# A change to a kernel

A Trainium2 kernel in Tile. Each change is traced through the code before it is run; then its result is given, and at the end why.

## The inputs

From the reference program:

~~~python
D_MODEL = 2048
BATCH = 1
SEQ = 256
DEPTH = 1
D_MIX = D_MODEL
CONV_CH = D_MIX // 4
CONV_WIDTH = 31
MLSTM_HEADS = 4
MLSTM_DH = D_MIX // 8
MLSTM_CH = MLSTM_HEADS * MLSTM_DH
QK_CONV_WIDTH = 4
MLSTM_CHUNK = 128
GM_GROUPS = 4
GM_CH = D_MIX // 4
GM_GROUP_CH = GM_CH // GM_GROUPS
GM_CHUNK = 128
D_FF = 4 * D_MODEL
EPS = 1e-6
IN_SIZES = (CONV_CH, CONV_CH,
            MLSTM_CH, MLSTM_CH, MLSTM_CH, MLSTM_CH,
            MLSTM_HEADS, MLSTM_HEADS,
            GM_CH, GM_CH)
N_IN = sum(IN_SIZES)
IN_SPLITS = tuple(int(s) for s in np.cumsum(IN_SIZES)[:-1])
kernel_name = "hybrid_conv_mlstm_gmlp_trunk"
_first_inputs = setup_inputs
_narrow_inputs = setup_inputs
~~~

The reference program's inputs, by name, type and shape:

~~~text
x: float32 [1, 256, 2048]
ln_mix_g: float32 [1, 2048]
w_in: float32 [1, 2048, 6152]
conv_w: float32 [1, 31, 512]
conv_b: float32 [1, 512]
conv_norm_g: float32 [1, 512]
conv_norm_b: float32 [1, 512]
qk_conv_w: float32 [1, 4, 2048]
qk_conv_b: float32 [1, 2048]
igate_b: float32 [1, 4]
fgate_b: float32 [1, 4]
mlstm_norm_g: float32 [1, 1024]
gm_norm_g: float32 [1, 512]
gm_norm_b: float32 [1, 512]
gm_w: float32 [1, 4, 128, 128]
gm_b: float32 [1, 4, 128]
w_out: float32 [1, 2048, 2048]
ln_mlp_g: float32 [1, 2048]
w_up: float32 [1, 2048, 8192]
w_down: float32 [1, 8192, 2048]
final_g: float32 [2048]
~~~

## The kernel

This version passes the check below.

~~~python
from contextlib import ExitStack
import concourse.bass as bass
import concourse.tile as tile
from concourse import mybir
from concourse.masks import make_identity
from concourse._compat import with_exitstack
F32 = mybir.dt.float32
F32R = mybir.dt.float32r
AF = mybir.ActivationFunctionType
ALU = mybir.AluOpType
PSUM = bass.MemoryType.PSUM
P = 128
T = 256
D = 2048
NK = D // P
NH = 4
DH = 256
NG = 4
CONVW = 31
QKW = 4
DFF = 8192
NQ = 4
EPS = 1e-6
RAW_BUFS, W_BUFS = 3, 5
SPLIT_AHEAD, DMA_AHEAD = 4, 10
UNITS = 2
TAIL = 4
HP = 200
ET = mybir.EngineType
IN_ORDER = [ET.Pool]
WARM = 12
UW = 2048 // UNITS
C_LNG = 0
C_CW = C_LNG + NK
C_CB = C_CW + 4 * CONVW
C_CNG = C_CB + 4
C_CNB = C_CNG + 4
C_QKW = C_CNB + 4
C_QKB = C_QKW + 16 * QKW
C_GMB = C_QKB + 16
C_LMG = C_GMB + NG
C_GB = C_LMG + NK
NCOL = C_GB + 1
R_MNG, R_GNG, R_GNB, R_FG = 0, 1024, 1536, 2048
NROW = 4096
@with_exitstack
def trunk(ctx: ExitStack, tc: tile.TileContext, x, xt, w_t, w_n, w_o, w_u, w_d, gw, gm_w, cols, rows, out):
    nc = tc.nc
    const = ctx.enter_context(tc.tile_pool(name="const", bufs=1))
    big = ctx.enter_context(tc.tile_pool(name="big", bufs=1))
    wpool = ctx.enter_context(tc.tile_pool(name="wpool", bufs=W_BUFS))
    work = ctx.enter_context(tc.tile_pool(name="work", bufs=1))
    two = ctx.enter_context(tc.tile_pool(name="two", bufs=2))
    small = ctx.enter_context(tc.tile_pool(name="small", bufs=1))
    acc = ctx.enter_context(tc.tile_pool(name="acc", bufs=2, space=PSUM))
    misc = ctx.enter_context(tc.tile_pool(name="misc", bufs=4, space=PSUM))
    ctx.enter_context(tc.manual_schedule(engines=set(IN_ORDER)))
    def mps(name):
        return misc.tile([P, 512], F32, tag="mps", name=name)
    pieces = [w_n[i] for i in range(8)]
    pieces += [w_t[i] for i in range(16)]
    pieces += [w_n[i] for i in range(8, 32)]
    pieces += [w_o[i] for i in range(16)]
    for q in range(NQ):
        pieces += [w_u[q * 16 + i] for i in range(16)]
        pieces += [w_d[q * 16 + i] for i in range(16)]
    raws, his, los = {}, {}, {}
    state = {"dma": 0, "split": 0, "later": {}}
    n_units = len(pieces) * UNITS
    def load_piece():
        j = state["dma"]
        state["dma"] += 1
        raw = wpool.tile([P, 2048], F32, tag="raw", name=f"raw{j}", bufs=RAW_BUFS)
        if j == 0:
            for i in range(4):
                if i % 2 == 0:
                    nc.sync.dma_start(xs4[:, i:i + 2, :], xt3[:, i:i + 2, :])
                nc.sync.dma_start(raw[:, i * 512:(i + 1) * 512], pieces[j][:, i * 512:(i + 1) * 512])
        elif j < 4:
            for i in range(2):
                k = 4 * j + 2 * i
                nc.sync.dma_start(xs4[:, k:k + 2, :], xt3[:, k:k + 2, :])
                nc.sync.dma_start(raw[:, i * 1024:(i + 1) * 1024], pieces[j][:, i * 1024:(i + 1) * 1024])
        else:
            nc.sync.dma_start(raw, pieces[j])
            if j == 4:
                nc.sync.dma_start(graw, gw)
                for t in range(2):
                    nc.sync.dma_start(xf[:, t], x[t * P:(t + 1) * P])
        raws[j] = raw
    def x_prep(k):
        g = colv[:, C_LNG + k:C_LNG + k + 1]
        nc.scalar.mul(xg[:, k, 0, :], xs4[:, k, :], g)
        nc.vector.scalar_tensor_tensor(out=xg[:, k, 1, :], in0=xs4[:, k, :], scalar=g,
                                       in1=xg[:, k, 0, :].bitcast(F32), op0=ALU.mult, op1=ALU.subtract)
    def split_unit():
        h = state["split"]
        state["split"] += 1
        parts = 1
        if h < 4 * UNITS:
            kn = 4 // UNITS
            for k in range(h * kn, (h + 1) * kn):
                x_prep(k)
            parts = 2 if h == 0 else 1
        raw = raws[h // UNITS][:, h % UNITS * UW:(h % UNITS + 1) * UW]
        hi = wpool.tile([P, UW], F32R, tag="hi", name=f"hi{h}")
        lo = wpool.tile([P, UW], F32R, tag="lo", name=f"lo{h}")
        n = UW // parts
        for i in range(parts):
            s = slice(i * n, (i + 1) * n)
            nc.scalar.copy(hi[:, s], raw[:, s])
            nc.vector.tensor_tensor(out=lo[:, s], in0=raw[:, s], in1=hi[:, s].bitcast(F32), op=ALU.subtract)
        his[h], los[h] = hi, lo
        if h % UNITS == UNITS - 1:
            raws.pop(h // UNITS)
    def advance(h):
        while state["dma"] * UNITS <= h + DMA_AHEAD and state["dma"] < len(pieces):
            load_piece()
        while state["split"] <= h + SPLIT_AHEAD and state["split"] < n_units:
            with tc.high_priority(HP):
                split_unit()
        for fn in state["later"].pop(h, []):
            fn()
    def later(h, fn):
        state["later"].setdefault(h, []).append(fn)
    xg = big.tile([P, NK, 2, T], F32R, tag="A", name="xg")
    scr = big.tile([P, 8192], F32, tag="B", name="scr")
    xts = scr[:, 0:4096].rearrange("p (k t) -> p k t", k=NK)
    qkT = scr[:, 0:4096].rearrange("p (k t) -> p k t", k=NK)
    colv = const.tile([P, NCOL], F32, name="colv")
    ident = const.tile([P, P], F32, name="ident")
    ones = const.tile([P, P], F32, name="ones")
    warm = const.tile([P, 8], F32, name="warm")
    nc.vector.memset(ones, 1.0)
    nc.vector.memset(warm, 1.0)
    nc.scalar.mul(warm, warm, 1.0)
    wps = mps("warm")
    for i in range(WARM):
        nc.tensor.matmul(wps[:, 0:P], lhsT=ones, rhs=ones, start=True, stop=True)
    make_identity(nc, ident)
    nhalf = const.tile([P, 8], F32, name="nhalf")
    nc.gpsimd.memset(nhalf, -0.5)
    gh = work.tile([P, NK, 100], F32R, tag="V", name="gh")
    graw = small.tile([P, NK, 8], F32, name="graw")
    nc.gpsimd.memset(gh.bitcast(F32), 0.0)
    xf = work.tile([P, 2, D], F32, tag="X", name="xf")
    nc.sync.dma_start(colv, cols)
    xt3 = xt.rearrange("p (k t) -> p k t", k=NK)
    xs4 = scr[:, 4096:8192].rearrange("p (k t) -> p k t", k=NK)
    cmask = const.tile([P, P], F32, name="cmask")
    nc.gpsimd.memset(cmask, 0.0)
    nc.gpsimd.affine_select(out=cmask, in_=cmask, pattern=[[1, P]], compare_op=ALU.is_ge, fill=1e30,
                            base=0, channel_multiplier=-1)
    selr = const.tile([36, NH, P], F32, name="selr")
    nc.gpsimd.memset(selr, 1.0)
    nc.gpsimd.affine_select(out=selr[0:32], in_=selr[0:32], pattern=[[1, NH], [0, P]], compare_op=ALU.is_equal,
                            fill=0.0, base=0, channel_multiplier=-1)
    nc.gpsimd.affine_select(out=selr[32:36], in_=selr[32:36], pattern=[[1, NH], [0, P]], compare_op=ALU.is_equal,
                            fill=0.0, base=0, channel_multiplier=-1)
    sel = const.tile([36, NH, P], F32R, name="sel")
    nc.gpsimd.tensor_copy(sel, selr)
    mr = const.tile([36, T], F32R, name="mr")
    nc.gpsimd.memset(mr.bitcast(F32), 0.0)
    wct = const.tile([P, NG, P], F32, name="wct")
    rowv = const.tile([P, 2048], F32, name="rowv")
    def rsqrt_cols(dst, src, n):
        nc.gpsimd.tensor_tensor(out=dst, in0=src, in1=nhalf[:, 0:n], op=ALU.pow)
    def diag_broadcast(dst, col2, name):
        dps = mps(name)
        for t in range(2):
            dg = two.tile([P, P], F32, tag="dg", name=f"{name}_dg{t}")
            nc.vector.tensor_scalar(out=dg, in0=ident, scalar1=col2[:, t:t + 1], scalar2=None, op0=ALU.mult)
            nc.tensor.matmul(dps[:, t * P:(t + 1) * P], lhsT=ones, rhs=dg, start=True, stop=True)
        nc.vector.tensor_copy(dst, dps[:, 0:T])
    def mm_t(pt, act, j, i):
        for h in range((j + i) * UNITS, (j + i + 1) * UNITS):
            advance(h)
            kn = NK // UNITS
            hi = his.pop(h).rearrange("p (k n) -> p k n", k=kn)
            lo = los.pop(h).rearrange("p (k n) -> p k n", k=kn)
            for kk in range(kn):
                k = h % UNITS * kn + kk
                a = dict(lhsT=hi[:, kk, :], rhs=act[:, k, :, :])
                b = dict(lhsT=lo[:, kk, :], rhs=act[:, k, 0, :])
                if k < NK - 1:
                    nc.tensor.matmul(pt[:, i, :], start=(k == 0), stop=False, **a)
                    nc.tensor.matmul(pt[:, i, 0:T], start=False, stop=False, **b)
                else:
                    nc.tensor.matmul(pt[:, i, 0:T], start=False, stop=False, **b)
                    nc.tensor.matmul(pt[:, i, :], start=False, stop=True, **a)
    def mm_n(pt, act, j, tail=0):
        kn = 4 // UNITS
        n = 4 * UNITS
        if not isinstance(pt, list):
            pt = [pt[:, 0, :], pt[:, 1, :]]
        def one(i, t, kk):
            hi = his[j * UNITS + i].rearrange("p (k n) -> p k n", k=kn)
            lo = los[j * UNITS + i].rearrange("p (k n) -> p k n", k=kn)
            k = i * kn + kk
            xh, xl = (act[:, k, s, t * P:(t + 1) * P] for s in range(2))
            nc.tensor.matmul(pt[t], lhsT=xh, rhs=hi[:, kk, :], start=(k == 0), stop=False)
            nc.tensor.matmul(pt[t], lhsT=xh, rhs=lo[:, kk, :], start=False, stop=False)
            nc.tensor.matmul(pt[t], lhsT=xl, rhs=hi[:, kk, :], start=False, stop=(k == NK - 1))
        for i in range(n - tail):
            advance(j * UNITS + i)
            for kk in range(kn):
                for t in range(2):
                    one(i, t, kk)
        if tail:
            advance(j * UNITS + n - 1)
            for t in range(2):
                for i in range(n - tail, n):
                    for kk in range(kn):
                        one(i, t, kk)
        for i in range(n):
            his.pop(j * UNITS + i)
            los.pop(j * UNITS + i)
    def acc_tile(name):
        return acc.tile([P, 2, 512], F32, tag="acc", name=name)
    sg = work.tile([P, 2, 512], F32, tag="sg", name="sg")
    pt = acc_tile("cg")
    mm_n(pt, xg, 0)
    for o_ in (0, 4):
        nc.scalar.copy(gh[:, :, o_ * 8:o_ * 8 + 4], graw[:, :, o_:o_ + 4])
        nc.vector.tensor_tensor(out=gh[:, :, 64 + o_ * 8:68 + o_ * 8], in0=graw[:, :, o_:o_ + 4],
                                in1=gh[:, :, o_ * 8:o_ * 8 + 4].bitcast(F32), op=ALU.subtract)
    gps = mps("gps")
    for k in range(NK):
        nc.tensor.matmul(gps[0:100, :], lhsT=gh[:, k, :], rhs=xg[:, k, :, :], start=(k == 0), stop=(k == NK - 1))
    rstd = const.tile([P, 2], F32, name="rstd")
    r1 = const.tile([P, T], F32, name="r1")
    ss = small.tile([P, 2], F32, name="ss")
    ss4 = small.tile([P, 2, 2], F32, name="ss4")
    for t in range(2):
        for i in range(2):
            junk = work.tile([P, D // 2], F32, tag="gv", name=f"junk{t}{i}")
            nc.scalar.activation(junk, xf[:, t, i * (D // 2):(i + 1) * (D // 2)], AF.Square,
                                 accum_out=ss4[:, t, i:i + 1])
    nc.vector.tensor_reduce(out=ss, in_=ss4, op=ALU.add, axis=mybir.AxisListType.X)
    nc.vector.tensor_scalar(out=ss, in0=ss, scalar1=1.0 / D, scalar2=EPS, op0=ALU.mult, op1=ALU.add)
    rsqrt_cols(rstd, ss, 2)
    diag_broadcast(r1, rstd, "r1ps")
    for t in range(2):
        nc.scalar.activation(sg[:, t, :], pt[:, t, :], AF.Sigmoid, scale=rstd[:, t:t + 1])
    pt = acc_tile("cv")
    mm_n(pt, xg, 4)
    for t in range(2):
        nc.vector.scalar_tensor_tensor(out=sg[:, t, :], in0=pt[:, t, :], scalar=rstd[:, t:t + 1], in1=sg[:, t, :],
                                       op0=ALU.mult, op1=ALU.mult)
    aT = work.tile([P, 4, CONVW - 1 + T], F32, tag="aT", name="aT")
    nc.gpsimd.memset(aT[:, :, 0:CONVW - 1], 0.0)
    for cp in range(2):
        ap_ = mps(f"aTp{cp}")
        for i in range(2):
            for t in range(2):
                c = 2 * cp + i
                nc.tensor.transpose(out=ap_[:, i * T + t * P:i * T + (t + 1) * P], in_=sg[:, t, c * P:(c + 1) * P],
                                    identity=ident)
        nc.scalar.copy(aT[:, 2 * cp:2 * cp + 2, CONVW - 1:], ap_.rearrange("p (c t) -> p c t", c=2))
    cvo = work.tile([P, 4, T], F32, tag="cvo", name="cvo")
    def tap(c, k):
        w = colv[:, C_CW + c * CONVW + k:C_CW + c * CONVW + k + 1]
        a, o = aT[:, c, k:k + T], cvo[:, c, :]
        if k == 0:
            nc.scalar.activation(o, a, AF.Identity, scale=w, bias=colv[:, C_CB + c:C_CB + c + 1])
        else:
            nc.vector.scalar_tensor_tensor(out=o, in0=a, scalar=w, in1=o, op0=ALU.mult, op1=ALU.add)
    for c in range(4):
        tap(c, 0)
    taps = [(c, k) for k in range(1, CONVW) for c in range(4)]
    U_QK, U_V, U_LN = 8 * UNITS, 24 * UNITS, 44 * UNITS
    for i, ck in enumerate(taps):
        later(U_QK + i if i < U_V - U_QK else U_V + (i - U_V + U_QK) * (U_LN - U_V) // (len(taps) - U_V + U_QK),
              lambda ck=ck: tap(*ck))
    gsb = scr[0:36, 6656:6912]
    gz = scr[0:36, 6912:7168]
    li = gz[0:NH, :]
    fr = scr[0:NH, 7168:7424]
    fa = gsb[0:NH]
    lf = scr[0:NH, 7424:7680]
    bb = scr[0:NH, 7680:7936]
    uu = scr[0:NH, 7936:8192]
    mm = small.tile([NH, T], F32, name="mm")
    up = gsb[0:NH, 0:P]
    er = fr
    m1 = small.tile([NH, 1], F32, name="m1")
    gcol = small.tile([P, 5, NH], F32, name="gcol")
    e0 = scr[:, 4096:5120].rearrange("p (h l) -> p h l", h=NH)
    e1 = scr[:, 5120:5632].rearrange("p (h l) -> p h l", h=NH)
    tm = scr[:, 5632:6656].rearrange("p (h l) -> p h l", h=NH)
    def gates_a():
        nc.scalar.copy(gsb, gps[64:100, 0:T])
        nc.vector.tensor_tensor(out=gz, in0=gps[0:36, T:2 * T], in1=gsb, op=ALU.add)
        nc.vector.tensor_tensor(out=gz, in0=gps[0:36, 0:T], in1=gz, op=ALU.add)
        nc.vector.tensor_tensor(out=gz, in0=gz, in1=r1[0:36, :], op=ALU.mult)
        nc.vector.tensor_scalar(out=gz, in0=gz, scalar1=colv[0:36, C_GB:C_GB + 1], scalar2=None, op0=ALU.add)
        nc.vector.tensor_copy(fr, gz[32:32 + NH, :])
        nc.scalar.activation(fa, fr, AF.Abs)
        nc.scalar.activation(fa, fa, AF.Exp, scale=-1.0)
        nc.scalar.activation(fa, fa, AF.Ln, bias=1.0)
        nc.vector.scalar_tensor_tensor(out=lf, in0=fr, scalar=0.0, in1=fa, op0=ALU.min, op1=ALU.subtract)
        for c in range(2):
            s = slice(c * P, (c + 1) * P)
            nc.vector.tensor_tensor_scan(out=bb[:, s], data0=lf[:, s], data1=lf[:, s], initial=0.0,
                                         op0=ALU.add, op1=ALU.bypass)
            nc.vector.tensor_tensor(out=uu[:, s], in0=li[:, s], in1=bb[:, s], op=ALU.subtract)
            nc.vector.tensor_tensor_scan(out=mm[:, s], data0=uu[:, s], data1=uu[:, s],
                                         initial=0.0 if c == 0 else m1, op0=ALU.max, op1=ALU.max)
            if c == 0:
                nc.vector.tensor_tensor(out=m1, in0=bb[:, P - 1:P], in1=mm[:, P - 1:P], op=ALU.add)
                nc.vector.tensor_scalar(out=up, in0=uu[:, 0:P], scalar1=bb[:, P - 1:P], scalar2=None, op0=ALU.add)
        nc.vector.tensor_tensor(out=er, in0=bb, in1=mm, op=ALU.add)
        nc.scalar.activation(er, er, AF.Exp, scale=-1.0)
    def gates_b():
        nc.scalar.copy(mr[0:NH], mm)
        nc.vector.tensor_tensor(out=mr[32:36], in0=mm, in1=mr[0:NH].bitcast(F32), op=ALU.subtract)
        gcp = mps("gcp")
        for i, src in enumerate((uu[:, 0:P], up, uu[:, P:T], er[:, 0:P], er[:, P:T])):
            nc.tensor.transpose(out=gcp[:, i * NH:(i + 1) * NH], in_=src, identity=ident[0:NH, 0:NH])
        nc.vector.tensor_copy(gcol.rearrange("p a h -> p (a h)"), gcp[:, 0:5 * NH])
    def gates_c():
        for hp in range(2):
            mb = mps(f"mb{hp}")
            for i in range(2):
                h = 2 * hp + i
                nc.tensor.matmul(mb[:, i * T:(i + 1) * T], lhsT=sel[:, h, :], rhs=mr, start=True, stop=True)
            mb3 = mb.rearrange("p (h l) -> p h l", h=2)
            hs = slice(2 * hp, 2 * hp + 2)
            for c in range(2):
                nc.vector.tensor_tensor(out=tm[:, hs, c * P:(c + 1) * P], in0=mb3[:, :, c * P:(c + 1) * P],
                                        in1=cmask.rearrange("p (o l) -> p o l", o=1).broadcast_to([P, 2, P]), op=ALU.add)
            for i in range(2):
                h = 2 * hp + i
                nc.scalar.activation(e0[:, h, P:T], mb3[:, i, P:T], AF.Exp, scale=-1.0, bias=gcol[:, 1, h:h + 1])
                nc.scalar.activation(e0[:, h, 0:P], tm[:, h, 0:P], AF.Exp, scale=-1.0, bias=gcol[:, 0, h:h + 1])
                nc.scalar.activation(e1[:, h, :], tm[:, h, P:T], AF.Exp, scale=-1.0, bias=gcol[:, 2, h:h + 1])
    for fn, h in ((gates_a, 22), (gates_b, 28), (gates_c, 32)):
        later(h, fn)
    for g in range(8):
        j = 8 + 2 * g
        pt = acc_tile(f"qk{g}")
        for i in range(2):
            mm_t(pt, xg, j, i)
        sb = two.tile([P, 2, T], F32, tag="sb", name=f"qk_sb{g}")
        nc.scalar.copy(sb, pt[:, :, T:2 * T])
        tt = two.tile([P, 2, T], F32, tag="tt", name=f"qk_t{g}")
        nc.vector.tensor_tensor(out=tt, in0=pt[:, :, 0:T], in1=sb, op=ALU.add)
        z = two.tile([P, 2, QKW - 1 + T], F32, tag="z", name=f"qk_z{g}")
        nc.gpsimd.memset(z[:, :, 0:QKW - 1], 0.0)
        for i in range(2):
            n = 2 * g + i
            nc.gpsimd.tensor_tensor(out=z[:, i, QKW - 1:], in0=tt[:, i, :], in1=r1, op=ALU.mult)
            cw = lambda k: colv[:, C_QKW + n * QKW + k:C_QKW + n * QKW + k + 1]
            ca = two.tile([P, T], F32, tag="ca", name=f"qk_c{n}")
            nc.scalar.activation(ca, z[:, i, QKW - 1:], AF.Identity, scale=cw(QKW - 1),
                                 bias=colv[:, C_QKB + n:C_QKB + n + 1])
            for k in range(QKW - 2, -1, -1):
                nc.vector.scalar_tensor_tensor(out=ca, in0=z[:, i, k:k + T], scalar=cw(k), in1=ca,
                                               op0=ALU.mult, op1=ALU.add)
            nc.scalar.activation(qkT[:, n, :], ca, AF.Silu)
        if g == 1:
            nc.sync.dma_start(wct, gm_w)
            nc.sync.dma_start(rowv, rows[0:1, 0:2048].broadcast_to([P, 2048]))
            for gi in range(NG):
                nc.gpsimd.affine_select(out=wct[:, gi, :], in_=wct[:, gi, :], pattern=[[1, P]],
                                        compare_op=ALU.is_ge, fill=0.0, base=0, channel_multiplier=-1)
    va = work.tile([P, 2, NH, DH + 2], F32, tag="V", name="va")
    nc.gpsimd.memset(va[:, :, :, DH:DH + 2], 1.0)
    for c in range(2):
        pt = acc_tile(f"v{c}")
        mm_n(pt, xg, 24 + 4 * c)
        for t in range(2):
            nc.scalar.mul(va[:, t, 2 * c:2 * c + 2, 0:DH], pt[:, t, :].rearrange("p (h e) -> p h e", h=2),
                          rstd[:, t:t + 1])
    for h in range(NH):
        sp = mps(f"sc{h}")
        for c, (lo_, hi_) in enumerate(((0, T), (P, T))):
            o = sp[:, 0:T] if c == 0 else sp[:, T:T + P]
            for dd in range(2):
                nc.tensor.matmul(o, lhsT=qkT[:, 8 + 2 * h + dd, c * P:(c + 1) * P], rhs=qkT[:, 2 * h + dd, lo_:hi_],
                                 start=(dd == 0), stop=(dd == 1))
        nc.vector.scalar_tensor_tensor(out=e0[:, h, :], in0=sp[:, 0:T], scalar=DH ** -0.5, in1=e0[:, h, :],
                                       op0=ALU.mult, op1=ALU.mult)
        nc.vector.scalar_tensor_tensor(out=e1[:, h, :], in0=sp[:, T:T + P], scalar=DH ** -0.5, in1=e1[:, h, :],
                                       op0=ALU.mult, op1=ALU.mult)
    nums = work.tile([P, 2, NH, DH + 2], F32, tag="X", name="nums")
    for t in range(2):
        for h in range(NH):
            np_ = mps(f"num{t}{h}")
            o = np_[:, 0:DH + 2]
            nc.tensor.matmul(o, lhsT=e0[:, h, t * P:(t + 1) * P], rhs=va[:, 0, h, :], start=True, stop=(t == 0))
            if t == 1:
                nc.tensor.matmul(o, lhsT=e1[:, h, :], rhs=va[:, 1, h, :], start=False, stop=True)
            nc.scalar.copy(nums[:, t, h, :], o)
    hsc = small.tile([P, 2, NH], F32, name="hsc")
    rec = small.tile([P, 2, NH], F32, name="rec")
    hss = small.tile([P, 2, NH], F32, name="hss")
    for t in range(2):
        den = nums[:, t, :, DH:DH + 1].rearrange("p h o -> p (h o)")
        nc.vector.scalar_tensor_tensor(out=hsc[:, t, :], in0=den, scalar=-1.0, in1=den, op0=ALU.mult, op1=ALU.max)
        nc.vector.tensor_tensor(out=hsc[:, t, :], in0=hsc[:, t, :], in1=gcol[:, 3 + t, :], op=ALU.max)
        nc.vector.reciprocal(rec[:, t, :], hsc[:, t, :])
        for h in range(NH):
            junk2 = two.tile([P, DH], F32, tag="ca", name=f"hj{t}{h}")
            nc.scalar.activation(junk2, nums[:, t, h, 0:DH], AF.Square, scale=rec[:, t, h:h + 1],
                                 accum_out=hss[:, t, h:h + 1])
    hss2 = hss.rearrange("p t h -> p (t h)")
    nc.vector.tensor_scalar(out=hss2, in0=hss2, scalar1=1.0 / DH, scalar2=EPS, op0=ALU.mult, op1=ALU.add)
    rsqrt_cols(hsc.rearrange("p t h -> p (t h)"), hss2, 8)
    nc.vector.tensor_tensor(out=hsc, in0=hsc, in1=rec, op=ALU.mult)
    def to_mix(dst, k0, pst):
        p3 = pst.rearrange("p (k t) -> p k t", k=2)
        nc.scalar.copy(dst[:, k0:k0 + 2, 0, :], p3)
        nc.vector.tensor_tensor(out=dst[:, k0:k0 + 2, 1, :], in0=p3, in1=dst[:, k0:k0 + 2, 0, :].bitcast(F32),
                                op=ALU.subtract)
    mix = big.tile([P, NK, 2, T], F32R, tag="B", name="mix")
    gv = work.tile([P, 2, 512], F32, tag="gv", name="gv")
    pt = acc_tile("gvp")
    mm_n(pt, xg, 32)
    mv = small.tile([P, 2, 2], F32, name="mv")
    st = small.tile([P, 2, 6], F32, name="st")
    gr = small.tile([P, 2], F32, name="gr")
    gr2 = small.tile([P, 2], F32, name="gr2")
    for t in range(2):
        nc.scalar.activation(gv[:, t, :], pt[:, t, :], AF.Gelu_apprx_tanh, scale=rstd[:, t:t + 1])
        nc.vector.bn_stats(out=st[:, t, :], in_=gv[:, t, :])
        nc.vector.bn_aggr(out=mv[:, t, :], in_=st[:, t, :])
        nc.vector.tensor_scalar(out=gr[:, t:t + 1], in0=mv[:, t, 1:2], scalar1=EPS, scalar2=None, op0=ALU.add)
    rsqrt_cols(gr2, gr, 2)
    h0 = 36 * UNITS
    spp = [mps(f"spp{t}") for t in range(2)]
    for t in range(2):
        nc.vector.tensor_scalar(out=gv[:, t, :], in0=gv[:, t, :], scalar1=mv[:, t, 0:1], scalar2=gr2[:, t:t + 1],
                                op0=ALU.subtract, op1=ALU.mult)
        nc.gpsimd.tensor_tensor(out=gv[:, t, :], in0=gv[:, t, :], in1=rowv[:, R_GNG:R_GNG + 512], op=ALU.mult)
        nc.gpsimd.tensor_tensor(out=gv[:, t, :], in0=gv[:, t, :], in1=rowv[:, R_GNB:R_GNB + 512], op=ALU.add)
        later(h0 + 4 + 2 * t, lambda t=t: [
            nc.tensor.matmul(spp[t][:, g * P:(g + 1) * P], lhsT=wct[:, g, :], rhs=gv[:, t, g * P:(g + 1) * P],
                             start=True, stop=True) for g in range(NG)])
    gu = work.tile([P, 2, 512], F32, tag="gv", name="gu")
    pt = acc_tile("gup")
    mm_n(pt, xg, 36)
    for t in range(2):
        nc.scalar.activation(gu[:, t, :], pt[:, t, :], AF.Gelu_apprx_tanh, scale=rstd[:, t:t + 1])
        for g in range(NG):
            gs = slice(g * P, (g + 1) * P)
            nc.vector.scalar_tensor_tensor(out=gu[:, t, gs], in0=spp[t][:, gs],
                                           scalar=colv[:, C_GMB + g:C_GMB + g + 1], in1=gu[:, t, gs],
                                           op0=ALU.add, op1=ALU.mult)
    def c_out(gp):
        cps = mps(f"cT{gp}")
        for i in range(2):
            for t in range(2):
                g = 2 * gp + i
                nc.tensor.transpose(out=cps[:, i * T + t * P:i * T + (t + 1) * P], in_=gu[:, t, g * P:(g + 1) * P],
                                    identity=ident)
        to_mix(mix, 2 * gp, cps)
    for gp in range(2):
        later(40 * UNITS + 3 + gp, lambda gp=gp: c_out(gp))
    st_ln = {}
    def ln_a():
        csum = two.tile([P, T], F32, tag="ca", name="csum")
        nc.gpsimd.tensor_tensor(out=csum, in0=cvo[:, 0, :], in1=cvo[:, 1, :], op=ALU.add)
        for c in (2, 3):
            nc.gpsimd.tensor_tensor(out=csum, in0=csum, in1=cvo[:, c, :], op=ALU.add)
        st_ln["m"] = mps_ = mps("lnm")
        nc.tensor.matmul(mps_[:, 0:T], lhsT=ones, rhs=csum, start=True, stop=True)
    def ln_a2():
        mps_ = st_ln["m"]
        for c in range(4):
            nc.vector.scalar_tensor_tensor(out=cvo[:, c, :], in0=mps_[:, 0:T], scalar=-1.0 / 512, in1=cvo[:, c, :],
                                           op0=ALU.mult, op1=ALU.add)
        st_ln["sq"] = sq = work.tile([P, 4, T], F32, tag="sg", name="sq")
        nc.scalar.activation(sq, cvo, AF.Square)
    def ln_b():
        sq = st_ln["sq"]
        vps = mps("lnv")
        for t in range(2):
            for c in range(4):
                nc.tensor.matmul(vps[:, t:t + 1], lhsT=sq[:, c, t * P:(t + 1) * P], rhs=ones[:, 0:1],
                                 start=(c == 0), stop=(c == 3))
        lnr = small.tile([P, 2], F32, name="lnr")
        nc.vector.tensor_scalar(out=lnr, in0=vps[:, 0:2], scalar1=1.0 / 512, scalar2=EPS, op0=ALU.mult, op1=ALU.add)
        st_ln["lnc"] = lnc = small.tile([P, 2], F32, name="lnc")
        rsqrt_cols(lnc, lnr, 2)
    def ln_c():
        lnb = two.tile([P, T], F32, tag="lnb", bufs=1, name="lnb")
        diag_broadcast(lnb, st_ln["lnc"], "lnps")
        for c in range(4):
            nc.vector.tensor_tensor(out=cvo[:, c, :], in0=cvo[:, c, :], in1=lnb, op=ALU.mult)
            ay = two.tile([P, T], F32, tag="ca", name=f"ay{c}")
            nc.scalar.activation(ay, cvo[:, c, :], AF.Silu, scale=colv[:, C_CNG + c:C_CNG + c + 1],
                                 bias=colv[:, C_CNB + c:C_CNB + c + 1])
            nc.scalar.copy(mix[:, 8 + c, 0, :], ay)
            nc.vector.tensor_tensor(out=mix[:, 8 + c, 1, :], in0=ay, in1=mix[:, 8 + c, 0, :].bitcast(F32), op=ALU.subtract)
    for i, fn in enumerate((ln_a, ln_a2, ln_b, ln_c)):
        later(U_LN + 1 + 3 * i, fn)
    og = work.tile([P, 2, NH, DH], F32, tag="V", name="og")
    for c in range(2):
        pt = acc_tile(f"o{c}")
        mm_n(pt, xg, 40 + 4 * c)
        for t in range(2):
            hs = slice(2 * c, 2 * c + 2)
            nc.scalar.activation(og[:, t, hs, :], pt[:, t, :].rearrange("p (h e) -> p h e", h=2), AF.Sigmoid,
                                 scale=rstd[:, t:t + 1])
            nc.gpsimd.tensor_tensor(out=og[:, t, hs, :].rearrange("p h e -> p (h e)"),
                                    in0=og[:, t, hs, :].rearrange("p h e -> p (h e)"),
                                    in1=rowv[:, R_MNG + c * 512:R_MNG + (c + 1) * 512], op=ALU.mult)
            for h in range(2 * c, 2 * c + 2):
                nc.vector.scalar_tensor_tensor(out=og[:, t, h, :], in0=nums[:, t, h, 0:DH],
                                               scalar=hsc[:, t, h:h + 1], in1=og[:, t, h, :],
                                               op0=ALU.mult, op1=ALU.mult)
        def hb_out(h):
            hp_ = mps(f"hbT{h}")
            for e in range(2):
                for t in range(2):
                    nc.tensor.transpose(out=hp_[:, e * T + t * P:e * T + (t + 1) * P],
                                        in_=og[:, t, h, e * P:(e + 1) * P], identity=ident)
            to_mix(mix, (4, 6, 12, 14)[h], hp_)
        for h in range(2):
            later((44 + 4 * c) * UNITS + 4 + h, lambda h=2 * c + h: hb_out(h))
    xr = work.tile([P, 2, D], F32, tag="X", name="xr")
    for t in range(2):
        nc.sync.dma_start(xr[:, t], x[t * P:(t + 1) * P])
    x2 = big.tile([P, NK, 2, T], F32R, tag="A", name="x2")
    st2 = small.tile([P, 2, 4], F32, name="st2")
    jb = 48
    for c in range(4):
        pt = acc_tile(f"wo{c}")
        mm_n(pt, mix, jb + 4 * c)
        cs = slice(c * 512, (c + 1) * 512)
        for t in range(2):
            nc.vector.tensor_tensor(out=xr[:, t, cs], in0=pt[:, t, :], in1=xr[:, t, cs], op=ALU.add)
            jk = two.tile([P, 512], F32, tag="z", name=f"jk{c}{t}")
            nc.scalar.activation(jk, xr[:, t, cs], AF.Square, accum_out=st2[:, t, c:c + 1])
        for cp in range(2):
            tps = mps(f"x2T{c}{cp}")
            for i in range(2):
                for t in range(2):
                    o = c * 512 + (2 * cp + i) * P
                    nc.tensor.transpose(out=tps[:, i * T + t * P:i * T + (t + 1) * P], in_=xr[:, t, o:o + P],
                                        identity=ident)
            for i in range(2):
                k = 4 * c + 2 * cp + i
                g = colv[:, C_LMG + k:C_LMG + k + 1]
                nc.scalar.mul(x2[:, k, 0, :], tps[:, i * T:(i + 1) * T], g)
                nc.vector.scalar_tensor_tensor(out=x2[:, k, 1, :], in0=tps[:, i * T:(i + 1) * T], scalar=g,
                                               in1=x2[:, k, 0, :].bitcast(F32), op0=ALU.mult, op1=ALU.subtract)
    r2 = const.tile([P, 2], F32, name="r2")
    nc.vector.tensor_reduce(out=r2, in_=st2, op=ALU.add, axis=mybir.AxisListType.X)
    nc.vector.tensor_scalar(out=r2, in0=r2, scalar1=1.0 / D, scalar2=EPS, op0=ALU.mult, op1=ALU.add)
    nc.vector.reciprocal(r2, r2)
    fgv = work.tile([P, D], F32, tag="V", name="fgv")
    nc.sync.dma_start(fgv, rows[0:1, R_FG:R_FG + D].broadcast_to([P, D]))
    st3 = small.tile([P, 2, 4], F32, name="st3")
    ssf = small.tile([P, 2], F32, name="ssf")
    rf = small.tile([P, 2], F32, name="rf")
    for q in range(NQ):
        jb = 64 + q * 32
        u = big.tile([P, NK, 2, T], F32R, tag="B", name=f"u{q}")
        for g in range(8):
            j = jb + 2 * g
            pt = acc_tile(f"up{q}{g}")
            for i in range(2):
                mm_t(pt, x2, j, i)
            sb = two.tile([P, 2, T], F32, tag="sb", name=f"u_sb{q}{g}")
            nc.scalar.copy(sb, pt[:, :, T:2 * T])
            tt = two.tile([P, 2, T], F32, tag="tt", name=f"u_t{q}{g}")
            nc.vector.tensor_tensor(out=tt, in0=pt[:, :, 0:T], in1=sb, op=ALU.add)
            nc.vector.scalar_tensor_tensor(out=tt, in0=tt, scalar=0.0, in1=tt, op0=ALU.max, op1=ALU.mult)
            nc.scalar.copy(u[:, 2 * g:2 * g + 2, 0, :], tt)
            nc.vector.tensor_tensor(out=u[:, 2 * g:2 * g + 2, 1, :], in0=tt,
                                    in1=u[:, 2 * g:2 * g + 2, 0, :].bitcast(F32), op=ALU.subtract)
        for c in range(4):
            last = q == NQ - 1
            j = jb + 16 + 4 * c
            if last and c == 3:
                pt = [mps("dl0"), mps("dl1")]
                mm_n(pt, u, j, tail=TAIL)
            else:
                pt = acc_tile(f"dn{q}{c}")
                pt = [pt[:, 0, :], pt[:, 1, :]]
                mm_n(pt, u, j)
            cs = slice(c * 512, (c + 1) * 512)
            for t in range(2):
                nc.vector.scalar_tensor_tensor(out=xr[:, t, cs], in0=pt[t], scalar=r2[:, t:t + 1],
                                               in1=xr[:, t, cs], op0=ALU.mult, op1=ALU.add)
                if last:
                    jk = two.tile([P, 512], F32, tag="z", name=f"jf{c}{t}")
                    nc.scalar.activation(jk, xr[:, t, cs], AF.Square, accum_out=st3[:, t, c:c + 1])
                    if c < 3:
                        nc.gpsimd.tensor_tensor(out=xr[:, t, cs], in0=xr[:, t, cs], in1=fgv[:, cs], op=ALU.mult)
                    if c == 2:
                        nc.vector.tensor_reduce(out=ssf[:, t:t + 1], in_=st3[:, t, 0:3], op=ALU.add,
                                                axis=mybir.AxisListType.X)
                        nc.vector.tensor_scalar(out=ssf[:, t:t + 1], in0=ssf[:, t:t + 1], scalar1=1.0 / D,
                                                scalar2=EPS, op0=ALU.mult, op1=ALU.add)
                    if c == 3:
                        rt = rf[:, t:t + 1]
                        nc.vector.tensor_scalar(out=rt, in0=st3[:, t, 3:4], scalar1=1.0 / D,
                                                scalar2=ssf[:, t:t + 1], op0=ALU.mult, op1=ALU.add)
                        rsqrt_cols(rt, rt, 1)
                        nc.vector.tensor_scalar(out=xr[:, t, 0:512], in0=xr[:, t, 0:512], scalar1=rt, scalar2=None,
                                                op0=ALU.mult)
                        nc.sync.dma_start(out[t * P:(t + 1) * P, 0:512], xr[:, t, 0:512])
                        nc.scalar.mul(xr[:, t, 512:1280], xr[:, t, 512:1280], rt)
                        nc.gpsimd.tensor_scalar(out=xr[:, t, 1280:1536], in0=xr[:, t, 1280:1536], scalar1=rt,
                                                scalar2=None, op0=ALU.mult)
                        nc.vector.scalar_tensor_tensor(out=xr[:, t, cs], in0=xr[:, t, cs], scalar=rt,
                                                       in1=fgv[:, cs], op0=ALU.mult, op1=ALU.mult)
                        nc.sync.dma_start(out[t * P:(t + 1) * P, 512:2048], xr[:, t, 512:2048])
def _layout(i):
    import numpy as np
    c = lambda a: np.ascontiguousarray(a)
    a = {k: np.asarray(v) for k, v in i.items()}
    w_in = a["w_in"][0]
    x = a["x"][0]
    CC, MC = 512, 1024
    o_cv, o_cg, o_q, o_k = 0, CC, 2 * CC, 2 * CC + MC
    o_v, o_o = o_k + MC, o_k + 2 * MC
    o_ig = o_o + MC
    o_gu = o_ig + 8
    o_gv = o_gu + 512
    def t_pieces(w):
        n = w.shape[1] // P
        return c(w.reshape(NK, P, n, P).transpose(2, 1, 0, 3).reshape(n, P, NK * P))
    def n_pieces(w):
        nch = w.shape[1] // 512
        ng = w.shape[0] // 512
        return w.reshape(ng, 4, P, nch, 512).transpose(3, 0, 2, 1, 4).reshape(nch * ng, P, 2048)
    cut = lambda o, n: w_in[:, o:o + n]
    w_t = t_pieces(cut(o_q, 2 * MC))
    w_n = c(np.concatenate([n_pieces(cut(o, n)) for o, n in
                            ((o_cg, CC), (o_cv, CC), (o_v, MC), (o_gv, 512), (o_gu, 512), (o_o, MC))]))
    wo = a["w_out"][0]
    w_o = c(n_pieces(np.concatenate([wo[1536:2048], wo[512:1024], wo[0:512], wo[1024:1536]])))
    w_u = t_pieces(a["w_up"][0])
    wd = a["w_down"][0]
    w_d = c(np.concatenate([n_pieces(wd[q * 2048:(q + 1) * 2048]) for q in range(NQ)]))
    gw = c(w_in[:, o_ig:o_ig + 8].reshape(NK, P, 8).transpose(1, 0, 2))
    xt = c(x.T.reshape(NK, P, T).transpose(1, 0, 2).reshape(P, NK * T))
    def cv(v):
        return v.reshape(-1, P).T
    gb = np.zeros((P, 1), np.float32)
    gb[0:4, 0] = a["igate_b"][0]
    gb[32:36, 0] = a["fgate_b"][0]
    cw = a["conv_w"][0].reshape(CONVW, 4, P).transpose(2, 1, 0).reshape(P, -1)
    qkw = a["qk_conv_w"][0].reshape(QKW, 16, P).transpose(2, 1, 0).reshape(P, -1)
    cols = c(np.concatenate([cv(a["ln_mix_g"][0]), cw, cv(a["conv_b"][0]), cv(a["conv_norm_g"][0]),
                             cv(a["conv_norm_b"][0]), qkw, cv(a["qk_conv_b"][0]), a["gm_b"][0].T,
                             cv(a["ln_mlp_g"][0]), gb], axis=1))
    rows = c(np.concatenate([a["mlstm_norm_g"][0], a["gm_norm_g"][0], a["gm_norm_b"][0], a["final_g"]])[None])
    gm_w = c(a["gm_w"][0].transpose(2, 0, 1))
    return dict(x=c(x), xt=xt, w_t=w_t, w_n=w_n, w_o=w_o, w_u=w_u, w_d=w_d, gw=gw, gm_w=gm_w, cols=cols, rows=rows)
def kernel(**inputs):
    import concourse.bacc as _bacc
    import concourse.tile as _tile
    from concourse.bass_utils import run_bass_kernel_spmd as _run
    nc = _bacc.Bacc("TRN2", target_bir_lowering=False, num_devices=1)
    arrays, args = {}, {}
    for name, a in _layout(inputs).items():
        arrays[f"in_{name}"] = a
        args[name] = nc.dram_tensor(f"in_{name}", a.shape, mybir.dt.from_np(a.dtype), kind="ExternalInput").ap()
    args["out"] = nc.dram_tensor("out_0", (T, D), F32, kind="ExternalOutput").ap()
    with _tile.TileContext(nc) as tc:
        trunk(tc, **args)
    r = _run(nc, [arrays], core_ids=[0])
    return r.results[0]["out_0"].reshape(1, T, D)
~~~

## The check

Each version is built for the chip and then run in the instruction-level simulator with its race detector on. The run must end, and the outputs must be finite and agree with the reference within bounds. A version can fail by a data race, a semaphore race, a deadlock, NaN or inf, wrong values, a read of memory that it has not written, or a refusal by the build. The simulator fills memory that was never written with NaN and refuses most reads of bytes that still belong to an earlier tile. Tile gives a tile its slot at its first write; tiles of one tag take their slots in the order in which the code first writes them, while other ready work may be reordered; a deadlock over slots is found when the kernel is built.

## Change 1, to the kernel above

~~~diff
--- before.py
+++ after.py
@@ -28,10 +28,9 @@
 HP = 200
 ET = mybir.EngineType
 IN_ORDER = [ET.Pool]
-WARM = 12
+WARM = 10
 UW = 2048 // UNITS
-C_LNG = 0
-C_CW = C_LNG + NK
+C_CW = 0
 C_CB = C_CW + 4 * CONVW
 C_CNG = C_CB + 4
 C_CNB = C_CNG + 4
@@ -40,7 +39,7 @@
 C_GMB = C_QKB + 16
 C_LMG = C_GMB + NG
 C_GB = C_LMG + NK
-NCOL = C_GB + 1
+NCOL = NK + C_GB + 1
 R_MNG, R_GNG, R_GNB, R_FG = 0, 1024, 1536, 2048
 NROW = 4096
 @with_exitstack
@@ -73,8 +72,9 @@
         raw = wpool.tile([P, 2048], F32, tag="raw", name=f"raw{j}", bufs=RAW_BUFS)
         if j == 0:
             for i in range(4):
-                if i % 2 == 0:
-                    nc.sync.dma_start(xs4[:, i:i + 2, :], xt3[:, i:i + 2, :])
+                if i < 2:
+                    ks = slice(0, 1) if i == 0 else slice(1, 4)
+                    nc.sync.dma_start(xs4[:, ks, :], xt3[:, ks, :])
                 nc.sync.dma_start(raw[:, i * 512:(i + 1) * 512], pieces[j][:, i * 512:(i + 1) * 512])
         elif j < 4:
             for i in range(2):
@@ -84,12 +84,13 @@
         else:
             nc.sync.dma_start(raw, pieces[j])
             if j == 4:
+                nc.sync.dma_start(colv, cols[:, NK:])
                 nc.sync.dma_start(graw, gw)
                 for t in range(2):
                     nc.sync.dma_start(xf[:, t], x[t * P:(t + 1) * P])
         raws[j] = raw
     def x_prep(k):
-        g = colv[:, C_LNG + k:C_LNG + k + 1]
+        g = lng[:, k:k + 1]
         nc.scalar.mul(xg[:, k, 0, :], xs4[:, k, :], g)
         nc.vector.scalar_tensor_tensor(out=xg[:, k, 1, :], in0=xs4[:, k, :], scalar=g,
                                        in1=xg[:, k, 0, :].bitcast(F32), op0=ALU.mult, op1=ALU.subtract)
@@ -127,7 +128,8 @@
     scr = big.tile([P, 8192], F32, tag="B", name="scr")
     xts = scr[:, 0:4096].rearrange("p (k t) -> p k t", k=NK)
     qkT = scr[:, 0:4096].rearrange("p (k t) -> p k t", k=NK)
-    colv = const.tile([P, NCOL], F32, name="colv")
+    colv = const.tile([P, NCOL - NK], F32, name="colv")
+    lng = const.tile([P, NK], F32, name="lng")
     ident = const.tile([P, P], F32, name="ident")
     ones = const.tile([P, P], F32, name="ones")
     warm = const.tile([P, 8], F32, name="warm")
@@ -144,7 +146,7 @@
     graw = small.tile([P, NK, 8], F32, name="graw")
     nc.gpsimd.memset(gh.bitcast(F32), 0.0)
     xf = work.tile([P, 2, D], F32, tag="X", name="xf")
-    nc.sync.dma_start(colv, cols)
+    nc.sync.dma_start(lng, cols[:, 0:NK])
     xt3 = xt.rearrange("p (k t) -> p k t", k=NK)
     xs4 = scr[:, 4096:8192].rearrange("p (k t) -> p k t", k=NK)
     cmask = const.tile([P, P], F32, name="cmask")
@@ -239,7 +241,7 @@
     nc.vector.tensor_reduce(out=ss, in_=ss4, op=ALU.add, axis=mybir.AxisListType.X)
     nc.vector.tensor_scalar(out=ss, in0=ss, scalar1=1.0 / D, scalar2=EPS, op0=ALU.mult, op1=ALU.add)
     rsqrt_cols(rstd, ss, 2)
-    diag_broadcast(r1, rstd, "r1ps")
+    later(12, lambda: diag_broadcast(r1, rstd, "r1ps"))
     for t in range(2):
         nc.scalar.activation(sg[:, t, :], pt[:, t, :], AF.Sigmoid, scale=rstd[:, t:t + 1])
     pt = acc_tile("cv")
@@ -249,14 +251,6 @@
                                        op0=ALU.mult, op1=ALU.mult)
     aT = work.tile([P, 4, CONVW - 1 + T], F32, tag="aT", name="aT")
     nc.gpsimd.memset(aT[:, :, 0:CONVW - 1], 0.0)
-    for cp in range(2):
-        ap_ = mps(f"aTp{cp}")
-        for i in range(2):
-            for t in range(2):
-                c = 2 * cp + i
-                nc.tensor.transpose(out=ap_[:, i * T + t * P:i * T + (t + 1) * P], in_=sg[:, t, c * P:(c + 1) * P],
-                                    identity=ident)
-        nc.scalar.copy(aT[:, 2 * cp:2 * cp + 2, CONVW - 1:], ap_.rearrange("p (c t) -> p c t", c=2))
     cvo = work.tile([P, 4, T], F32, tag="cvo", name="cvo")
     def tap(c, k):
         w = colv[:, C_CW + c * CONVW + k:C_CW + c * CONVW + k + 1]
@@ -265,10 +259,20 @@
             nc.scalar.activation(o, a, AF.Identity, scale=w, bias=colv[:, C_CB + c:C_CB + c + 1])
         else:
             nc.vector.scalar_tensor_tensor(out=o, in0=a, scalar=w, in1=o, op0=ALU.mult, op1=ALU.add)
-    for c in range(4):
-        tap(c, 0)
+    def conv_in():
+        for cp in range(2):
+            ap_ = mps(f"aTp{cp}")
+            for i in range(2):
+                for t in range(2):
+                    c = 2 * cp + i
+                    nc.tensor.transpose(out=ap_[:, i * T + t * P:i * T + (t + 1) * P], in_=sg[:, t, c * P:(c + 1) * P],
+                                        identity=ident)
+            nc.scalar.copy(aT[:, 2 * cp:2 * cp + 2, CONVW - 1:], ap_.rearrange("p (c t) -> p c t", c=2))
+        for c in range(4):
+            tap(c, 0)
     taps = [(c, k) for k in range(1, CONVW) for c in range(4)]
-    U_QK, U_V, U_LN = 8 * UNITS, 24 * UNITS, 44 * UNITS
+    U_QK, U_V, U_LN = 8 * UNITS + 4, 24 * UNITS, 44 * UNITS - 2
+    later(U_QK - 3, conv_in)
     for i, ck in enumerate(taps):
         later(U_QK + i if i < U_V - U_QK else U_V + (i - U_V + U_QK) * (U_LN - U_V) // (len(taps) - U_V + U_QK),
               lambda ck=ck: tap(*ck))
@@ -384,36 +388,34 @@
         nc.vector.scalar_tensor_tensor(out=e1[:, h, :], in0=sp[:, T:T + P], scalar=DH ** -0.5, in1=e1[:, h, :],
                                        op0=ALU.mult, op1=ALU.mult)
     nums = work.tile([P, 2, NH, DH + 2], F32, tag="X", name="nums")
-    for t in range(2):
-        for h in range(NH):
-            np_ = mps(f"num{t}{h}")
-            o = np_[:, 0:DH + 2]
-            nc.tensor.matmul(o, lhsT=e0[:, h, t * P:(t + 1) * P], rhs=va[:, 0, h, :], start=True, stop=(t == 0))
-            if t == 1:
-                nc.tensor.matmul(o, lhsT=e1[:, h, :], rhs=va[:, 1, h, :], start=False, stop=True)
-            nc.scalar.copy(nums[:, t, h, :], o)
     hsc = small.tile([P, 2, NH], F32, name="hsc")
     rec = small.tile([P, 2, NH], F32, name="rec")
     hss = small.tile([P, 2, NH], F32, name="hss")
-    for t in range(2):
-        den = nums[:, t, :, DH:DH + 1].rearrange("p h o -> p (h o)")
-        nc.vector.scalar_tensor_tensor(out=hsc[:, t, :], in0=den, scalar=-1.0, in1=den, op0=ALU.mult, op1=ALU.max)
-        nc.vector.tensor_tensor(out=hsc[:, t, :], in0=hsc[:, t, :], in1=gcol[:, 3 + t, :], op=ALU.max)
-        nc.vector.reciprocal(rec[:, t, :], hsc[:, t, :])
-        for h in range(NH):
-            junk2 = two.tile([P, DH], F32, tag="ca", name=f"hj{t}{h}")
-            nc.scalar.activation(junk2, nums[:, t, h, 0:DH], AF.Square, scale=rec[:, t, h:h + 1],
-                                 accum_out=hss[:, t, h:h + 1])
-    hss2 = hss.rearrange("p t h -> p (t h)")
-    nc.vector.tensor_scalar(out=hss2, in0=hss2, scalar1=1.0 / DH, scalar2=EPS, op0=ALU.mult, op1=ALU.add)
-    rsqrt_cols(hsc.rearrange("p t h -> p (t h)"), hss2, 8)
-    nc.vector.tensor_tensor(out=hsc, in0=hsc, in1=rec, op=ALU.mult)
-    def to_mix(dst, k0, pst):
-        p3 = pst.rearrange("p (k t) -> p k t", k=2)
-        nc.scalar.copy(dst[:, k0:k0 + 2, 0, :], p3)
-        nc.vector.tensor_tensor(out=dst[:, k0:k0 + 2, 1, :], in0=p3, in1=dst[:, k0:k0 + 2, 0, :].bitcast(F32),
-                                op=ALU.subtract)
-    mix = big.tile([P, NK, 2, T], F32R, tag="B", name="mix")
+    def nums_out():
+        for t in range(2):
+            for h in range(NH):
+                np_ = mps(f"num{t}{h}")
+                o = np_[:, 0:DH + 2]
+                nc.tensor.matmul(o, lhsT=e0[:, h, t * P:(t + 1) * P], rhs=va[:, 0, h, :], start=True, stop=(t == 0))
+                if t == 1:
+                    nc.tensor.matmul(o, lhsT=e1[:, h, :], rhs=va[:, 1, h, :], start=False, stop=True)
+                nc.scalar.copy(nums[:, t, h, :], o)
+    def nums_norm():
+        for t in range(2):
+            den = nums[:, t, :, DH:DH + 1].rearrange("p h o -> p (h o)")
+            nc.vector.scalar_tensor_tensor(out=hsc[:, t, :], in0=den, scalar=-1.0, in1=den, op0=ALU.mult, op1=ALU.max)
+            nc.vector.tensor_tensor(out=hsc[:, t, :], in0=hsc[:, t, :], in1=gcol[:, 3 + t, :], op=ALU.max)
+            nc.vector.reciprocal(rec[:, t, :], hsc[:, t, :])
+            for h in range(NH):
+                junk2 = two.tile([P, DH], F32, tag="ca", name=f"hj{t}{h}")
+                nc.scalar.activation(junk2, nums[:, t, h, 0:DH], AF.Square, scale=rec[:, t, h:h + 1],
+                                     accum_out=hss[:, t, h:h + 1])
+        hss2 = hss.rearrange("p t h -> p (t h)")
+        nc.vector.tensor_scalar(out=hss2, in0=hss2, scalar1=1.0 / DH, scalar2=EPS, op0=ALU.mult, op1=ALU.add)
+        rsqrt_cols(hsc.rearrange("p t h -> p (t h)"), hss2, 8)
+        nc.vector.tensor_tensor(out=hsc, in0=hsc, in1=rec, op=ALU.mult)
+    later(32 * UNITS + 2, nums_out)
+    later(32 * UNITS + 4, nums_norm)
     gv = work.tile([P, 2, 512], F32, tag="gv", name="gv")
     pt = acc_tile("gvp")
     mm_n(pt, xg, 32)
@@ -437,6 +439,12 @@
         later(h0 + 4 + 2 * t, lambda t=t: [
             nc.tensor.matmul(spp[t][:, g * P:(g + 1) * P], lhsT=wct[:, g, :], rhs=gv[:, t, g * P:(g + 1) * P],
                              start=True, stop=True) for g in range(NG)])
+    mix = big.tile([P, NK, 2, T], F32R, tag="B", name="mix")
+    def to_mix(dst, k0, pst):
+        p3 = pst.rearrange("p (k t) -> p k t", k=2)
+        nc.scalar.copy(dst[:, k0:k0 + 2, 0, :], p3)
+        nc.vector.tensor_tensor(out=dst[:, k0:k0 + 2, 1, :], in0=p3, in1=dst[:, k0:k0 + 2, 0, :].bitcast(F32),
+                                op=ALU.subtract)
     gu = work.tile([P, 2, 512], F32, tag="gv", name="gu")
     pt = acc_tile("gup")
     mm_n(pt, xg, 36)
@@ -459,10 +467,13 @@
         later(40 * UNITS + 3 + gp, lambda gp=gp: c_out(gp))
     st_ln = {}
     def ln_a():
-        csum = two.tile([P, T], F32, tag="ca", name="csum")
+        csum = two.tile([P, T], F32, tag="lns", bufs=1, name="csum")
         nc.gpsimd.tensor_tensor(out=csum, in0=cvo[:, 0, :], in1=cvo[:, 1, :], op=ALU.add)
         for c in (2, 3):
             nc.gpsimd.tensor_tensor(out=csum, in0=csum, in1=cvo[:, c, :], op=ALU.add)
+        st_ln["s"] = csum
+    def ln_a1():
+        csum = st_ln["s"]
         st_ln["m"] = mps_ = mps("lnm")
         nc.tensor.matmul(mps_[:, 0:T], lhsT=ones, rhs=csum, start=True, stop=True)
     def ln_a2():
@@ -472,19 +483,20 @@
                                            op0=ALU.mult, op1=ALU.add)
         st_ln["sq"] = sq = work.tile([P, 4, T], F32, tag="sg", name="sq")
         nc.scalar.activation(sq, cvo, AF.Square)
+        nc.gpsimd.tensor_tensor(out=sq[:, 0:2, :], in0=sq[:, 0:2, :], in1=sq[:, 2:4, :], op=ALU.add)
+        nc.gpsimd.tensor_tensor(out=sq[:, 0, :], in0=sq[:, 0, :], in1=sq[:, 1, :], op=ALU.add)
     def ln_b():
         sq = st_ln["sq"]
         vps = mps("lnv")
         for t in range(2):
-            for c in range(4):
-                nc.tensor.matmul(vps[:, t:t + 1], lhsT=sq[:, c, t * P:(t + 1) * P], rhs=ones[:, 0:1],
-                                 start=(c == 0), stop=(c == 3))
+            nc.tensor.matmul(vps[:, t:t + 1], lhsT=sq[:, 0, t * P:(t + 1) * P], rhs=ones[:, 0:1],
+                             start=True, stop=True)
         lnr = small.tile([P, 2], F32, name="lnr")
         nc.vector.tensor_scalar(out=lnr, in0=vps[:, 0:2], scalar1=1.0 / 512, scalar2=EPS, op0=ALU.mult, op1=ALU.add)
         st_ln["lnc"] = lnc = small.tile([P, 2], F32, name="lnc")
         rsqrt_cols(lnc, lnr, 2)
     def ln_c():
-        lnb = two.tile([P, T], F32, tag="lnb", bufs=1, name="lnb")
+        lnb = two.tile([P, T], F32, tag="lns", bufs=1, name="lnb")
         diag_broadcast(lnb, st_ln["lnc"], "lnps")
         for c in range(4):
             nc.vector.tensor_tensor(out=cvo[:, c, :], in0=cvo[:, c, :], in1=lnb, op=ALU.mult)
@@ -493,8 +505,8 @@
                                  bias=colv[:, C_CNB + c:C_CNB + c + 1])
             nc.scalar.copy(mix[:, 8 + c, 0, :], ay)
             nc.vector.tensor_tensor(out=mix[:, 8 + c, 1, :], in0=ay, in1=mix[:, 8 + c, 0, :].bitcast(F32), op=ALU.subtract)
-    for i, fn in enumerate((ln_a, ln_a2, ln_b, ln_c)):
-        later(U_LN + 1 + 3 * i, fn)
+    for i, fn in zip((1, 4, 6, 8, 10), (ln_a, ln_a1, ln_a2, ln_b, ln_c)):
+        later(U_LN + i, fn)
     og = work.tile([P, 2, NH, DH], F32, tag="V", name="og")
     for c in range(2):
         pt = acc_tile(f"o{c}")
@@ -531,8 +543,6 @@
         cs = slice(c * 512, (c + 1) * 512)
         for t in range(2):
             nc.vector.tensor_tensor(out=xr[:, t, cs], in0=pt[:, t, :], in1=xr[:, t, cs], op=ALU.add)
-            jk = two.tile([P, 512], F32, tag="z", name=f"jk{c}{t}")
-            nc.scalar.activation(jk, xr[:, t, cs], AF.Square, accum_out=st2[:, t, c:c + 1])
         for cp in range(2):
             tps = mps(f"x2T{c}{cp}")
             for i in range(2):
@@ -546,6 +556,9 @@
                 nc.scalar.mul(x2[:, k, 0, :], tps[:, i * T:(i + 1) * T], g)
                 nc.vector.scalar_tensor_tensor(out=x2[:, k, 1, :], in0=tps[:, i * T:(i + 1) * T], scalar=g,
                                                in1=x2[:, k, 0, :].bitcast(F32), op0=ALU.mult, op1=ALU.subtract)
+        for t in range(2):
+            jk = two.tile([P, 512], F32, tag="z", name=f"jk{c}{t}")
+            nc.scalar.activation(jk, xr[:, t, cs], AF.Square, accum_out=st2[:, t, c:c + 1])
     r2 = const.tile([P, 2], F32, name="r2")
     nc.vector.tensor_reduce(out=r2, in_=st2, op=ALU.add, axis=mybir.AxisListType.X)
     nc.vector.tensor_scalar(out=r2, in0=r2, scalar1=1.0 / D, scalar2=EPS, op0=ALU.mult, op1=ALU.add)
@@ -600,15 +613,16 @@
                         nc.vector.tensor_scalar(out=rt, in0=st3[:, t, 3:4], scalar1=1.0 / D,
                                                 scalar2=ssf[:, t:t + 1], op0=ALU.mult, op1=ALU.add)
                         rsqrt_cols(rt, rt, 1)
-                        nc.vector.tensor_scalar(out=xr[:, t, 0:512], in0=xr[:, t, 0:512], scalar1=rt, scalar2=None,
-                                                op0=ALU.mult)
-                        nc.sync.dma_start(out[t * P:(t + 1) * P, 0:512], xr[:, t, 0:512])
-                        nc.scalar.mul(xr[:, t, 512:1280], xr[:, t, 512:1280], rt)
-                        nc.gpsimd.tensor_scalar(out=xr[:, t, 1280:1536], in0=xr[:, t, 1280:1536], scalar1=rt,
+                        rows_ = slice(t * P, (t + 1) * P)
+                        nc.vector.tensor_scalar(out=xr[:, t, 0:512], in0=xr[:, t, 0:512], scalar1=rt,
                                                 scalar2=None, op0=ALU.mult)
+                        nc.sync.dma_start(out[rows_, 0:512], xr[:, t, 0:512])
+                        for lo_, hi_ in ((512, 1024), (1024, 1536)):
+                            nc.scalar.mul(xr[:, t, lo_:hi_], xr[:, t, lo_:hi_], rt)
+                            nc.sync.dma_start(out[rows_, lo_:hi_], xr[:, t, lo_:hi_])
                         nc.vector.scalar_tensor_tensor(out=xr[:, t, cs], in0=xr[:, t, cs], scalar=rt,
                                                        in1=fgv[:, cs], op0=ALU.mult, op1=ALU.mult)
-                        nc.sync.dma_start(out[t * P:(t + 1) * P, 512:2048], xr[:, t, 512:2048])
+                        nc.sync.dma_start(out[rows_, cs], xr[:, t, cs])
 def _layout(i):
     import numpy as np
     c = lambda a: np.ascontiguousarray(a)
~~~

### Trace

Step 1. Hunks in order.
- Constants: `WARM` 12 to 10; `C_LNG` goes, `C_CW = 0`, `NCOL = NK + C_GB + 1`.
- `load_piece`: xs4 slices at j 0 become 0:1 and 1:4; at j 4 a DMA fills `colv` from `cols[:, NK:]`.
- `x_prep` reads the new tile `lng`; `colv` shrinks by NK columns; the early DMA fills `lng`.
- `diag_broadcast(r1, ...)` goes to `later(12)`.
- aT transposes and tap 0 go into `conv_in`, unit `U_QK - 3`; `U_QK` gains 4, `U_LN` loses 2.
- The nums matmuls and normalisation go to units 66 and 68; `mix` and `to_mix` are created later.
- Layer norm: `csum` and `lnb` share tag "lns", bufs 1; `ln_a1` is split off; Pool sums `sq`; `ln_b` uses one matmul per t; new firing units.
- wo: the Square activations follow the transposes.
- Tail: column ranges and output DMAs are regrouped.

Step 2. Do the column offsets still agree with `_layout`? The array holds 16+124+4+4+4+64+16+4+16+1 = 253 columns. The new offsets are CW 0, CB 124, CNG 128, CNB 132, QKW 136, QKB 200, GMB 216, LMG 220, GB 236. `NCOL` is 253, `colv` is 237 wide, and `cols[:, 16:]` is 237 wide with cw first. `lng` takes columns 0 to 15, read as `lng[:, k:k + 1]` for k 0..15. No other line names `C_LNG`. The indices match.

Step 3. Is anything read from `colv` before it is written? `advance(0)` runs `load_piece` while `dma*2 <= 10`, so pieces 0 to 5 are traced there, j 4 included. The first reader is `tap(c, 0)` inside unit 17, and the qk weights come later. The `lng` DMA is traced before `mm_n(pt, xg, 0)`, hence before `x_prep(0)`. Tile derives both waits from the tile accesses.

Step 4. Can the `colv` DMA sit behind a wait that needs `colv`? raw has 3 slots, so raw4 needs raw1 released, which needs split units 2 and 3. Those units read raw, xs4 and `lng` only, and `advance(0)` traces splits 0 to 4. Nothing on that path touches `colv`, so no cycle forms.

Step 5. xs4 coverage: j 0 loads k 0, then 1..3; j 1 loads 4:6 and 6:8; j 3 ends with 14:16. All sixteen are written. Unit 0 preps k 0 and 1, and unit 1 preps k 2 and 3, after their DMAs in trace order.

Step 6. r1: `later(12)` is registered before `mm_n(pt, xg, 4)`, whose units are 8 to 15, so it fires. Both follow the write. Its matmuls go to a misc bank, while the open accumulation is in an acc bank; live tiles do not share a bank, so no `first_mm` clears the other group's bits (the Trainium skill, "PSUM — Partial Sum Buffer").

Step 7. `conv_in`: unit 16+4-3 = 17, registered before qk g 0 starts at 16. It reads `sg`, complete after the cv pass, writes aT columns 30 on, and runs tap 0. The memset covers columns 0..29. Taps: 120 in all; i 0..27 land on units 20..47; the rest land on `48 + (i-28)*38//92`, from 48 to 48+91*38//92 = 85. Tap 0 precedes them all, and `ln_a` at 87 follows them all. For misc slots, gps lives until 22, with r1ps, aTp0 and aTp1 beside it: four tiles for four slots, and only gps outlasts its own short use. That part is sound.

Step 8. nums: `later(66)` and `later(68)` are registered before `mm_n(pt, xg, 32)`, units 64 to 71. Does any input lose its memory first? e0 and e1 lie in scr, tag "B"; the next tile of that tag is `mix`, first written by `c_out` at 83 (40*2+3). va, tag "V", gives way to `og`, first written after unit 87. nums, tag "X", follows xf, whose last reads are the Squares after unit 7; xr is loaded after the o loop, when the og products have read nums. hsc is read only in that o loop. The closures capture e0, e1, va, nums and gcol, none rebound. `to_mix` is defined before `c_out` fires.

Step 9. Pool keeps program order. At unit 68 it meets the hsc `pow`, which needs hss from ScalarE, which needs unit 66's matmuls. Those need sources already traced, and no earlier Pool instruction depends on a later one. The "ca" tiles hj are each read by nobody after their activation, so the two slots rotate. No wait closes a ring.

Step 10. Layer norm units are 87, 90, 92, 94, 96. The first lies in o c 0 (80..87), the next three in o c 1 (88..95), the last in wo c 0 (96..103). Registration precedes unit 80. mix consumers: unit 96+i reads k 2i and 2i+1. `ln_c` at 96 writes k 8..11, read from 100; hb heads 0 and 1 at 92 and 93 write k 4..7, read from 98; heads 2 and 3 at 100 and 101 write 12..15, read from 102; `c_out` at 83 and 84 writes 0..3. `advance` runs before that unit's matmuls. Every k is written first.

Step 11. "lns" has one slot: csum is written at 87, last read by the `ln_a1` matmul at 90; lnb is first written at 96 by a copy that depends on lnc, itself later than that matmul. A deadlock would need csum to wait for lnb, and it does not.

Step 12. Is the Pool sum right? `sq[:, 0:2] += sq[:, 2:4]` gives 0+2 and 1+3; then slot 0 += slot 1 gives all four. Output equals in0 exactly, operands are SBUF, and each element stays on its own partition, so the stale read between Q7 cores that the Trainium skill describes ("GPSIMD Engine Reference") does not arise. `ln_b` reads `sq[:, 0, ...]` with `start=True, stop=True`: t 1 clears the bank's bits, not t 0's data, and t 0 needs no further addition. The sum over 512 channels is unchanged. `sq` takes tag "sg" after `conv_in` read sg at 17.

Step 13. wo: Square reads xr after the add and nothing rewrites xr before the down pass; all st2 columns are filled before the reduce.

Step 14. Tail: 0:512 on VectorE, 512:1024 and 1024:1536 on ScalarE, cs 1536:2048 with fgv. The first three were multiplied by fgv on Pool for c 0..2. Each range is scaled once, then stored once, and together they cover 2048 columns.

Step 15. Space is near the limit, in bytes per partition at 32 B rounding: big 65536, wpool 65536, const 19072, work 41504, two 16448, small 2176; total 210272 against about 212,800. colv 960 plus lng 64 equals the former 1024, and "lns" replaces "lnb" at 1024. Even 128 B rounding gives about 212600. It fits.

Step 16. No fault was found. The riskiest new access is `nums_out` reading e0 and va deep in the gv pass; `later(40 * UNITS + 3 + gp, ...)`, the first write of mix, closes it at unit 83, and og closes later still. The forecast is that the version passes.

Verdict before the run: it passes the check (chance of passing: 91 in 100).

### Result

The version passed the check.

## Why change 1 passed

A near version read memory that it had not written, or went out of bounds:

~~~text
RuntimeError: Attempt to read data for sbuf tensor mix_1881 (id: 264) accessed memory that's potentially conflicting with
  - scr_82 (line 127, id: 7)
~~~

From that version to this one (the hunks that bear on the fault; 14 others are left out):

~~~diff
--- before.py
+++ after.py
@@ -266,8 +260,18 @@
         else:
             nc.vector.scalar_tensor_tensor(out=o, in0=a, scalar=w, in1=o, op0=ALU.mult, op1=ALU.add)
-    for c in range(4):
-        tap(c, 0)
+    def conv_in():
+        for cp in range(2):
+            ap_ = mps(f"aTp{cp}")
+            for i in range(2):
+                for t in range(2):
+                    c = 2 * cp + i
+                    nc.tensor.transpose(out=ap_[:, i * T + t * P:i * T + (t + 1) * P], in_=sg[:, t, c * P:(c + 1) * P],
+                                        identity=ident)
+            nc.scalar.copy(aT[:, 2 * cp:2 * cp + 2, CONVW - 1:], ap_.rearrange("p (c t) -> p c t", c=2))
+        for c in range(4):
+            tap(c, 0)
     taps = [(c, k) for k in range(1, CONVW) for c in range(4)]
-    U_QK, U_V, U_LN = 8 * UNITS, 24 * UNITS, 44 * UNITS
+    U_QK, U_V, U_LN = 8 * UNITS + 4, 24 * UNITS, 44 * UNITS - 2
+    later(U_QK - 3, conv_in)
     for i, ck in enumerate(taps):
         later(U_QK + i if i < U_V - U_QK else U_V + (i - U_V + U_QK) * (U_LN - U_V) // (len(taps) - U_V + U_QK),
@@ -498,6 +506,6 @@
             nc.scalar.copy(mix[:, 8 + c, 0, :], ay)
             nc.vector.tensor_tensor(out=mix[:, 8 + c, 1, :], in0=ay, in1=mix[:, 8 + c, 0, :].bitcast(F32), op=ALU.subtract)
-    for i, fn in enumerate((ln_a, ln_a1, ln_a2, ln_b, ln_c)):
-        later(U_LN + 1 + 3 * i, fn)
+    for i, fn in zip((1, 4, 6, 8, 10), (ln_a, ln_a1, ln_a2, ln_b, ln_c)):
+        later(U_LN + i, fn)
     og = work.tile([P, 2, NH, DH], F32, tag="V", name="og")
     for c in range(2):
~~~

Layer norm now has five deferred stages, and its last, `ln_c`, writes mix k 8..11. In wo c 0, unit 96+i reads k 2i and 2i+1, so k 8 is first read in unit 100. `mm_n` calls `advance` before that unit's matmuls, so `ln_c` must fire at unit 100 or earlier. With `U_LN = 44 * UNITS - 2` = 86 and `zip((1, 4, 6, 8, 10), ...)`, the stages fire at 87, 90, 92, 94 and 96, four units early.

The near version had the same five functions, but `U_LN` was 88 and the rule was `U_LN + 1 + 3 * i`: 89, 92, 95, 98, 101. Unit 100's matmuls therefore read mix k 8 and 9 before the code wrote them. mix and scr share the single slot of tag "B", so those bytes still belonged to scr, which matches the message's `mix_1881` against `scr_82`. The message names no index; k 8 is the likely first one, by this count.

The kernel at the top used the same 3-unit spacing with four functions: `ln_c` fell on 98, before 100. The rule is from the code: a deferred write must be traced before its consumer. The refusal itself is the message's.

On a chip. No chip run of this version is shown, and a pass in the simulator leaves that open.

The trace in hindsight. Step 10 decided it: it lists 87, 90, 92, 94, 96 and sets `ln_c` at 96 against "k 8..11, read from 100", the margin that the near version missed by one unit. Two false statements: step 4, "Those units read raw, xs4 and `lng` only", since the same units also read back `xg` and `hi`, which they write; and step 8, "hsc is read only in that o loop"; `nums_norm` also reads it, in the max with `gcol`, in `reciprocal` and in the product with `rec`. Both conclusions stand. Step 9's "Pool keeps program order" rests on the unprinted meaning of `manual_schedule`. The result settles, for the build, that the tiles of step 15 fit and that the slot order of steps 9 and 11 does not deadlock. Step 16 named `nums_out` as the riskiest access; the near run shows that `ln_c` into mix was the tighter one.

To carry over. When a chain of deferred functions gains a stage, recompute the unit at which the last one fires and compare it with the unit whose matmuls first read its output, since a read traced ahead of its write can find the slot's earlier tile.
